# A change to a kernel

A Trainium2 kernel in Tile. Each change is traced through the code before it is run; then its result is given, and at the end why.

## The inputs

From the reference program:

~~~python
D_MODEL = 2048
BATCH = 1
SEQ = 512
DEPTH = 1
DEC_BATCH = 8
DEC_SEQ = 8
PAST_LEN = 2048
PAGE_SIZE = 128
N_BRANCH = 4
BRANCH_W = D_MODEL // 2
A_HD = 64
A_HEADS = BRANCH_W // A_HD
A_DECAY_LORA = 64
A_AAA_LORA = 64
B_HD = 64
B_HEADS = BRANCH_W // B_HD
B_KV_HEADS = B_HEADS // 8
WINDOW = 128
ROPE_THETA = 10000.0
C_HEADS = 8
C_V = BRANCH_W // C_HEADS
C_QK = C_V // 2
C_CONV = 4
D_HEADS = 8
D_QK = BRANCH_W // D_HEADS
D_V = BRANCH_W // D_HEADS
CHUNK = 64
LN_EPS = 1e-5
NEG_INF = -1e30
ALPHA = (2 * DEPTH) ** 0.25
BETA = (8 * DEPTH) ** -0.25
A_COLS = 3 * BRANCH_W + A_DECAY_LORA + A_AAA_LORA
B_COLS = (B_HEADS + 2 * B_KV_HEADS) * B_HD
C_CONV_COLS = 2 * C_HEADS * C_QK
C_COLS = C_CONV_COLS + C_HEADS * C_V + 2 * C_HEADS
D_COLS = D_HEADS * (2 * D_QK + D_V)
MIX_COLS = A_COLS + B_COLS + C_COLS + D_COLS
IN_COLS = MIX_COLS + N_BRANCH * BRANCH_W + N_BRANCH * D_MODEL
kernel_name = 'hybrid_rwkv7_swa_mlstm_retention_step'
_first_inputs = setup_inputs
~~~

The reference program's inputs, by name, type and shape:

~~~text
x_prompt: float32 [1, 512, 2048]
x_sample: float32 [8, 8, 2048]
state_rwkv_S: float32 [1, 8, 16, 64, 64]
state_rwkv_shift: float32 [1, 8, 3200]
cache_swa_k: float32 [1, 8, 128, 2, 64]
cache_swa_v: float32 [1, 8, 128, 2, 64]
state_mlstm_C: float32 [1, 8, 8, 64, 128]
state_mlstm_n: float32 [1, 8, 8, 64]
state_mlstm_m: float32 [1, 8, 8]
state_mlstm_conv: float32 [1, 8, 3, 1024]
state_ret_S: float32 [1, 8, 8, 128, 128]
w_in: float32 [1, 2048, 21904]
a_mu: float32 [1, 3200]
a_w0: float32 [1, 1024]
a_w_up: float32 [1, 64, 1024]
a_a0: float32 [1, 1024]
a_a_up: float32 [1, 64, 1024]
a_k_k: float32 [1, 1024]
a_k_a: float32 [1, 1024]
a_r_k: float32 [1, 16, 64]
a_ln_g: float32 [1, 1024]
a_ln_b: float32 [1, 1024]
b_sinks: float32 [1, 16]
c_conv_w: float32 [1, 4, 1024]
c_conv_b: float32 [1, 1024]
c_i_bias: float32 [1, 8]
c_f_bias: float32 [1, 8]
c_ln_g: float32 [1, 1024]
c_ln_b: float32 [1, 1024]
d_ln_g: float32 [1, 1024]
d_ln_b: float32 [1, 1024]
w_branch: float32 [1, 4, 1024, 2048]
w_out: float32 [1, 2048, 2048]
ln_g: float32 [1, 2048]
ln_b: float32 [1, 2048]
~~~

## The kernel

This version passes the check below. Parts that the changes do not touch are left out, as marked.

~~~python
from contextlib import ExitStack
from types import SimpleNamespace
import numpy as np
import concourse.bass as bass
import concourse.tile as tile
from concourse import mybir
from concourse._compat import with_exitstack
FP32 = mybir.dt.float32
F32R = mybir.dt.float32r
ACTF = mybir.ActivationFunctionType
ALU = mybir.AluOpType
AX = mybir.AxisListType
PSUM = bass.MemoryType.PSUM
NOSYNC = mybir.DependencyInfo(mybir.DependencyClass.NoSync, mybir.DependencyReason.DATA)
DRAM = bass.MemoryType.DRAM
P = 128
D = 2048
SEQ = 512
# ... lines 19 to 36 left out
def _tile_columns():
    cols, at = [], {}
    def add(name, idx):
        at[name] = len(cols)
# ... lines 41 to 58 left out
    for i in range(4):
        for j in range(8):
            blk = perm_b[128 * j:128 * j + 128] if i == 1 else 128 * j + r(128)
            add(f"z{i}_{j}", OFF_Z + 1024 * i + blk)
        for c in range(16):
            add(f"g{i}_{c}", OFF_G + 2048 * i + 128 * c + r(128))
# ... lines 65 to 151 left out
def shift_mix(S, pool, ps, col, out, result):
    V, act, tt, stt = S.V, S.act, S.tt, S.stt
# ... lines 154 to 167 left out
    stt(out[:, 0:SEQ], out[:, 0:SEQ], mu, pa[:, 1:1 + SEQ], ALU.mult, ALU.add)
    stt(os, os, mu, sv[:, :, 1:9], ALU.mult, ALU.add)
    return result
def branch_a(S):
    with S.tc.tile_pool(name="bra", bufs=1) as pool:
# ... lines 173 to 175 left out
        a.ask(1, "kr")
        S.pump(FILL_FIRST)
        a.grams(0)
        for j in range(8):
# ... lines 180 to 182 left out
            if j < 6:
                a.ask(j + 2, "kr")
# ... lines 185 to 187 left out
        S.nc.sync.dma_start(out=S.O["o_shift"], in_=S.oshift)
class RwkvBranch:
    HALF = (slice(0, 64), slice(64, P))
# ... lines 191 to 193 left out
    def __init__(self, S, pool):
        self.S, self.pool = S, pool
# ... lines 196 to 198 left out
        S.shift = pool.tile([P, 25, 8], FP32, name="shift")
        nc.sync.dma_start(out=S.shift, in_=S.I["s_shift"])
        S.oshift = pool.tile([P, 25, 9], FP32, name="oshift")
# ... lines 202 to 213 left out
        for h in range(2):
            r = self.HALF[h]
            S.G.tensor_copy(out=self.Z[r, :, h, self.SLOT_I[h]],
                            in_=S.ident[r, r].unsqueeze(1).to_broadcast([64, 9, 64]))
# ... lines 218 to 228 left out
        S = self.S
# ... lines 230 to 241 left out
    def prepare(self, j):
        S, pool, nc = self.S, self.pool, self.S.nc
        V, G, act, tt, stt, mm, tr, pm = S.V, S.G, S.act, S.tt, S.stt, S.mm, S.tr, S.pm
# ... lines 245 to 248 left out
        V.tensor_scalar(out=kk, in0=k, scalar1=S.par("k_k", j), scalar2=None, op0=ALU.mult)
        act(sq, kk, ACTF.Square)
        S.pump(FILL_SQUARES)
        ps = pm()
# ... lines 253 to 272 left out
        V.tensor_tensor_scan(out=cum, data0=self.rm, data1=s1, initial=0.0, op0=ALU.mult, op1=ALU.add)
# ... lines 274 to 282 left out
        for dst, n, c0, c1 in ((nb, P, 0, 4), (nb4, 64, 4, 5)):
            m = 2 * (c1 - c0)
            V.tensor_copy(out=dst[0:n].rearrange("p (h d) -> p h d", h=m),
                          in_=nr[0:n, 2 * c0:2 * c1].unsqueeze(2).to_broadcast([n, m, 64]))
        S.pump(FILL_NORM)
        for c0, c1 in ((0, 4), (4, 5)):
# ... lines 289 to 292 left out
            ts = slice(0, SEQ) if c0 == 0 else slice(SEQ, T)
# ... lines 294 to 296 left out
        stt(t2, ta, 1.0, kk, ALU.add, ALU.mult)
        tt(kk, kk, s1)
        V.tensor_scalar(out=ta, in0=ta, scalar1=-1.0, scalar2=S.pph[:, 16 + j:17 + j], op0=ALU.add, op1=ALU.mult)
        stt(k, ta, 1.0, k, ALU.add, ALU.mult)
# ... lines 301 to 322 left out
    def invert(self, TT, mu, tu, tmp, m12):
        S, n = self.S, 36 * NG
        act, mm, tr, pm, V = S.act, S.mm, S.tr, S.pm, S.V
        for _ in range(ROWS_BEFORE):
            yield 1
        for i in range(HB - 1):
            a = min(i // NG + 1, NJ)
            w = HB - 1 - i
            S.tt(tmp[0:n, 0:a, 0:w], tu[0:n, 0:a, i:i + 1].to_broadcast([n, a, w]),
                 mu[0:n, i, i + 1:HB].unsqueeze(1).to_broadcast([n, a, w]), eng=S.G)
            S.tt(tu[0:n, 0:a, i + 1:HB], tu[0:n, 0:a, i + 1:HB], tmp[0:n, 0:a, 0:w], ALU.subtract, eng=S.G)
            yield 1
        for _ in range(ROWS_STORE):
            yield 1
        td = S.dpool.tile([36, NJ, NG, HB], FP32, tag="td", name="td", bufs=2)
        S.paced(S.nc.sync.dma_start(out=td.rearrange("c a g t -> g c a t"), in_=tu[0:n]))
        for _ in range(ROWS_LOAD):
# ... lines 340 to 345 left out
        for _ in range(ROWS_AFTER):
            yield 1
        t11, g = self.tile("t11", (9, HB)), self.tile("g12", (9, HB))
        up = (slice(0, HB), slice(64, 64 + HB))
        down = (slice(HB, 64), slice(64 + HB, P))
# ... lines 351 to 358 left out
        for _ in range(ROWS_JOIN):
            yield 1
        ps = [pm() for _ in range(2)]
# ... lines 362 to 364 left out
        two = lambda x: x.rearrange("p c t -> p (c t)")
        act(two(g[down[0]]), ps[0][down[0], 0:9 * HB], scale=-1.0)
        V.tensor_scalar(out=two(g[down[1]]), in0=ps[1][down[1], 0:9 * HB], scalar1=-1.0, scalar2=None, op0=ALU.mult)
        for _ in range(ROWS_JOIN):
            yield 1
        ps = [pm() for _ in range(2)]
# ... lines 371 to 379 left out
        for _ in range(ROWS_JOIN):
            yield 1
    def triangle(self, j):
        S, nc, st = self.S, self.S.nc, self.st[j]
        V, act, tt, mm, pm = S.V, S.act, S.tt, S.mm, S.pm
# ... lines 385 to 387 left out
        for c0, n in ((0, 8), (8, 1)):
            S.pump(FILL_PRODUCTS if c0 == 0 else 1)
            ps = [pm() for _ in range(2)]
# ... lines 391 to 396 left out
            for h in range(2):
                rs = self.HALF[h]
                tt(m1[rs, c0:c0 + n], ps[h][rs, 0:64 * n].rearrange("p (c t) -> p c t", c=n),
                   mk[rs].unsqueeze(1).to_broadcast([64, n, 64]))
# ... lines 401 to 413 left out
        nc.sync.dma_start(out=mu[0:36 * NG].rearrange("p a b -> p (a b)"),
                          in_=m1d.unsqueeze(0).broadcast_to([NG, 36, HB * HB]))
        S.side.append(self.invert(self.TT[j % 2], mu, tu, tmp, m12))
    def grams(self, j):
        S, nc, st = self.S, self.S.nc, self.st[j]
        V, G, act, tt, stt, mm, tr, pm = S.V, S.G, S.act, S.tt, S.stt, S.mm, S.tr, S.pm
# ... lines 420 to 430 left out
        for c0, n in ((0, 4), (4, 4), (8, 1)):
            S.pump(2)
            grams = [pm() for _ in range(2)]
            for c in range(n):
                for h in range(2):
                    rs = self.HALF[h]
                    kr = Z[rs, c0 + c, h, 0::2] if h == 0 else Z[rs, c0 + c, h, 0:2]
                    mm(grams[h][:, c * P:c * P + P], bk[rs, c0 + c].rearrange("p a b -> p (a b)"), kr)
            for h in range(2):
# ... lines 440 to 443 left out
                b1 = lambda x: x.unsqueeze(1).to_broadcast([64, n, 64])
                if n > 1:
                    tt(BN[rs, c0:c0 + n, 1 - self.SLOT_B[h]], pv[rs, :, 1], b1(mk[rs, 2]))
                    dst = Z[ri, c0:c0 + n, h, 0::2] if h == 0 else Z[ri, c0:c0 + n, h, 0:2]
                    tt(dst, pv[ri], mk[ri, 1:3].unsqueeze(1).to_broadcast([64, n, 2, 64]))
# ... lines 449 to 489 left out
    def recur(self, j):
        S, nc, st = self.S, self.S.nc, self.st.pop(j)
        V, G, act, tt, stt, mm, tr, pm = S.V, S.G, S.act, S.tt, S.stt, S.mm, S.tr, S.pm
# ... lines 493 to 496 left out
        e8 = S.eye8.rearrange("p (a b) -> p a b", a=8).unsqueeze(3).to_broadcast([P, 8, 8, 8])
        for s in range(2):
            G.tensor_tensor(out=krm[:, :, s].rearrange("p b (a t) -> p b a t", a=8),
                            in0=st["krs"][:, s].rearrange("p (a t) -> p a t", a=8).unsqueeze(1).to_broadcast([P, 8, 8, 8]),
                            in1=e8, op=ALU.mult)
        yt = self.tile("e0", (9, 64))
        two = lambda x: x.rearrange("p a b -> p (a b)")
# ... lines 504 to 509 left out
        for c in range(8):
# ... lines 511 to 523 left out
            for h in range(2):
                rs, ri = self.HALF[h], self.HALF[1 - h]
                cs = slice(64 * h, 64 * h + 64)
                V.tensor_scalar(out=SV[rs, c + 1, h], in0=py[rs, cs], scalar1=dl[rs, c:c + 1], scalar2=None, op0=ALU.mult)
# ... lines 528 to 542 left out
        mr = S.mrow.unsqueeze(2)
        tt(exp[:, 0], pu[:, 0:64].unsqueeze(1).to_broadcast([P, 8, 64]), mr.to_broadcast([P, 8, 64]))
        for h in range(2):
            ri = self.HALF[1 - h]
            G.tensor_tensor(out=exp[ri, 1], in0=self.Vb[ri, h].unsqueeze(1).to_broadcast([64, 8, 64]),
                            in1=mr[ri].to_broadcast([64, 8, 64]), op=ALU.mult)
# ... lines 549 to 553 left out
        ps = pm()
        mm(ps, self.bbd, exp[:, 0].rearrange("p b v -> p (b v)"), stop=False)
        mm(ps, self.kbd, exp[:, 1].rearrange("p b v -> p (b v)"), start=False)
        so = self.tile("e1")[:, 0:SEQ].rearrange("p (b v) -> p b v", b=8)
        for h in range(2):
            rs = self.HALF[h]
            tt(so[rs], ps[rs].rearrange("p (b v) -> p b v", b=8), S0[rs, :, 64 * h:64 * h + 64], ALU.add)
        tt(so, so, dl[:, 8:16].unsqueeze(2).to_broadcast([P, 8, 64]))
        nc.sync.dma_start(out=S.O["o_rwkv"][j], in_=so)
        bst = self.tile("bst", (9, 6))
        mv = self.tile("bmv", (9, 2))
        for c in range(9):
            V.bn_stats(out=bst[:, c], in_=yt[:, c])
            V.bn_aggr(out=mv[:, c], in_=bst[:, c])
        rs_ = S.rstd(self.pool, mv[:, :, 1], 9)
        tt(yt, yt, mv[:, :, 0:1].to_broadcast([P, 9, 64]), ALU.subtract)
        y = self.tile("e2")
        g, b = S.par("a_g", j), S.par("a_b", j)
        for c0, n in ((0, 4), (4, 4), (8, 1)):
            for h in range(2):
                ri = self.HALF[1 - h]
                tt(self.Yn[ri, 0:n, 64 * h:64 * h + 64], yt[ri, c0:c0 + n],
                   rs_[ri, c0:c0 + n].unsqueeze(2).to_broadcast([64, n, 64]))
            S.pump(FILL_OUT if c0 == 0 else 3)
            ps = pm()
            for c in range(n):
                tr(ps[:, c * P:c * P + P], self.Yn[:, c], S.ident)
            pv = ps[:, 0:n * P].rearrange("p (c s t) -> p c s t", c=n, s=2)
            for h in range(2):
                rs = self.HALF[h]
                act(y[rs, c0 * 64:c0 * 64 + n * 64].rearrange("p (c t) -> p c t", c=n), pv[rs, :, 1 - h], ACTF.Identity,
                    scale=g[rs], bias=b[rs])
        tt(y, y, st["bo"], ALU.add)
        S.finish_y(0, j, y)
def branch_b(S):
    nc, V, mm, tr, act, tt, stt, pm = S.nc, S.V, S.mm, S.tr, S.act, S.tt, S.stt, S.pm
    with S.tc.tile_pool(name="brb", bufs=1) as pool:
        cos, sin = S.const(pool, "cos64"), S.const(pool, "sin64")
        mask = S.const(pool, "bmask")
        mask_s = S.const(pool, "bmask_s").rearrange("p (b k) -> p b k", b=8)
        ck = pool.tile([P, 8, P], FP32, name="ck")
        nc.sync.dma_start(out=ck, in_=S.I["s_ck"])
        cv = pool.tile([P, 8, P], FP32, name="cvc")
        nc.sync.dma_start(out=cv, in_=S.I["s_cv"])
        nc.sync.dma_start(out=S.O["o_ck"], in_=S.I["s_ck2"][:, DS:P])
        nc.sync.dma_start(out=S.O["o_cv"], in_=S.I["s_cv2"][:, DS:P])
        def values(ps):
            vc = pool.tile([P, T], FP32, name="bvc")
            act(S.two(vc), S.flat(ps))
            return vc
        def ask(j):
            if j < 8:
                S.ask(f"b_q{j}", lambda ps: rope(S, pool, ps, cos, sin, 32, "bqr", 3))
        S.ask("b_k", lambda ps: rope(S, pool, ps, cos, sin, 32, "bkr"))
        S.ask("b_v", values)
        ask(0)
        ask(1)
        kr = S.need("b_k")
        nc.sync.dma_start(out=S.O["o_kn"], in_=kr)
        vc = S.need("b_v")
        nc.sync.dma_start(out=S.O["o_vn"], in_=vc)
        vt = pool.tile([P, 4, P], FP32, name="bvt")
        vts = pool.tile([64, P], FP32, name="bvts")
        S.pump(2)
        p1, p2 = pm(), pm()
        for c in range(4):
            tr(p1[:, c * P:c * P + P], vc[:, c * P:c * P + P], S.ident)
        tr(p2[0:64, 0:P], vc[:, SEQ:], S.ident)
        act(vt, p1.rearrange("p (c d) -> p c d", c=4))
        act(vts, p2[0:64, 0:P])
        qs = pool.tile([P, 8, 64], FP32, name="bqs")
        kh, kl = pool.tile([P, SEQ], F32R, name="bkh"), pool.tile([P, SEQ], F32R, name="bkl")
        S.split(kh, kl, kr[:, 0:SEQ])
        def scores(j):
            qr = S.need(f"b_q{j}")
            if j == 0:
                S.pump(12)
            ask(j + 2)
            V.tensor_copy(out=qs[:, j], in_=qr[:, SEQ:])
            qh = pool.tile([P, SEQ], F32R, tag="bqh", name="bqh", bufs=2)
            ql = pool.tile([P, SEQ], F32R, tag="bql", name="bql", bufs=2)
            S.split(qh, ql, qr[:, 0:SEQ])
# ... lines 636 to 655 stand in the diff
            tt(nm, nm, sk, ALU.max)
            V.tensor_scalar(out=nm, in0=nm, scalar1=-1.0, scalar2=None, op0=ALU.mult)
            den = pool.tile([P, 4, 2], FP32, tag="bden", name="bden", bufs=2)
            sm = pool.tile([P, 4, 2], FP32, tag="bsm", name="bsm", bufs=2)
            for n in range(4):
                for e in range(2):
                    act(s[:, n, e], s[:, n, e], ACTF.Exp, bias=nm[:, n, e:e + 1], accum_out=sm[:, n, e:e + 1])
            tt(den, sk, nm, ALU.add)
            act(den, den, ACTF.Exp)
            tt(den, den, sm, ALU.add)
            V.reciprocal(out=den, in_=den)
            for e in range(2):
                tt(s[:, :, e], s[:, :, e], den[:, :, e:e + 1].to_broadcast([P, 4, 256]), eng=S.G)
            return s
# ... lines 670 to 678 stand in the diff
                    act(pt[:, e, half, n0:4], ps[:, n0 * P:512].rearrange("p (n q) -> p n q", q=P))
            S.pump(4)
            ps = pm()
            for n in range(4):
                for e in range(2):
                    rs = slice(64 * e, 64 * e + 64)
                    cs = slice(n * P, n * P + P)
                    if n:
                        mm(ps[rs, cs], vt[:, n - 1, rs], pt[:, e, 0, n], stop=False)
                    mm(ps[rs, cs], vt[:, n, rs], pt[:, e, 1, n], start=(n == 0))
            y = pool.tile([P, SEQ], FP32, tag="by", name="by", bufs=2)
            act(y, ps)
            nc.sync.dma_start(out=S.yd[1, :, j, 0:SEQ], in_=y)
        before = scores(0)
        S.pump(13)
        for j in range(8):
            after = scores(j + 1) if j < 7 else None
            S.pump(8 if j < 7 else 13)
            outputs(j, before)
            before = after
        s = pool.tile([P, 4, 2, 256], FP32, tag="bs", name="bss", bufs=2).rearrange("p a b c -> p (a b c)")
        s = s[:, 0:8 * 192].rearrange("p (b k) -> p b k", b=8)
        for b in range(8):
            S.pump(1)
            for e in range(2):
                rs = slice(64 * e, 64 * e + 64)
                ps = pm()
                q = pool.tile([P, 8, 8], FP32, tag="bqb", name="bqb", bufs=4)
                V.tensor_copy(out=q[rs], in_=qs[rs, :, b * 8:b * 8 + 8])
                q = q[rs].rearrange("p j t -> p (j t)")
                mm(ps[rs, 0:P], q, ck[rs, b])
                mm(ps[rs, P:192], q, kr[rs, SEQ:])
                stt(s[rs, b], ps[rs, 0:192], 0.125, mask_s[rs, b], ALU.mult, ALU.add)
        nm = pool.tile([P, 8], FP32, name="bnms")
        V.tensor_reduce(out=nm, in_=s, op=ALU.max, axis=AX.X)
        sink = S.par("sink_s")
        V.tensor_scalar(out=nm, in0=nm, scalar1=sink, scalar2=-1.0, op0=ALU.max, op1=ALU.mult)
        den = pool.tile([P, 8], FP32, name="bdens")
        sm = pool.tile([P, 8], FP32, name="bsms")
        for b in range(8):
            act(s[:, b], s[:, b], ACTF.Exp, bias=nm[:, b:b + 1], accum_out=sm[:, b:b + 1])
        act(den, nm, ACTF.Exp, bias=sink)
        tt(den, den, sm, ALU.add)
        V.reciprocal(out=den, in_=den)
        tt(s, s, den.unsqueeze(2).to_broadcast([P, 8, 192]))
        S.pump(16)
        pt = pool.tile([P, 2, 2, 4, P], FP32, tag="bpt", name="bpts", bufs=2).rearrange("p a b c d -> p (a b c) d")[:, 0:8]
        ptn = pool.tile([64, 8, P], FP32, name="bptn")
        for b0 in range(0, 8, 4):
            ps, pn = pm(), pm()
            for b in range(4):
                tr(ps[:, b * P:b * P + P], s[:, b0 + b, 0:P], S.ident)
                tr(pn[0:64, b * P:b * P + P], s[:, b0 + b, P:192], S.ident)
            act(pt[:, b0:b0 + 4], ps.rearrange("p (b q) -> p b q", b=4))
            act(ptn[:, b0:b0 + 4], pn[0:64].rearrange("p (b q) -> p b q", b=4))
        S.pump(2)
        ps = pm()
        for b in range(8):
            for e in range(2):
                rs = slice(64 * e, 64 * e + 64)
                mm(ps[rs, b * 64:b * 64 + 64], cv[:, b, rs], pt[:, b, rs], stop=False)
                mm(ps[rs, b * 64:b * 64 + 64], vts[:, rs], ptn[:, b, rs], start=False)
        ys = pool.tile([P, 8, 8, 8], FP32, name="bys")
        act(ys.rearrange("p j b t -> p b j t"), ps.rearrange("p (b j t) -> p b j t", b=8, j=8))
        nc.sync.dma_start(out=S.yd[1, :, :, SEQ:], in_=ys.rearrange("p j b t -> p j (b t)"))
def gate_rows(S, pool, dpool):
    nc, V, A, act, tt, stt, mm, pm = S.nc, S.V, S.A, S.act, S.tt, S.stt, S.mm, S.pm
    lo = pool.tile([64, T], FP32, tag="glo", name="glo")
    gt = pool.tile([64, T], FP32, tag="ggt", name="ggt")
    def finish(ps):
        act(S.two(lo), S.flat(ps)[64:P])
        tt(S.two(gt), S.flat(ps)[0:64], S.two(lo), ALU.add)
    S.ask("c_g", finish)
    S.need("c_g")
    n = 8
    def row(name):
        return pool.tile([n, T], FP32, tag="g_" + name, name="g_" + name)
    def samp(t):
        return t[:, SEQ:].rearrange("p (b t) -> p b t", b=8)
    li, xf, ab = row("r1"), row("r2"), row("r3")
    act(li, gt[0:8], ACTF.Identity, bias=S.par("gbias", 0, slice(0, 8)))
    act(xf, gt[32:40], ACTF.Identity, bias=S.par("gbias", 1, slice(32, 40)))
# ... lines 761 to 769 left out
    V.tensor_tensor_scan(out=F, data0=rm, data1=lf, initial=0.0, op0=ALU.mult, op1=ALU.add)
# ... lines 771 to 783 left out
    for c in range(4):
        cs = slice(c * P, c * P + P)
# ... lines 786 to 788 left out
    tt(samp(sc), samp(fm), m0.unsqueeze(2).to_broadcast([n, 8, 8]), ALU.add)
    tt(samp(wj), samp(lm), samp(fm)[:, :, 7:8].to_broadcast([n, 8, 8]), ALU.add)
# ... lines 791 to 813 left out
    with S.tc.tile_pool(name="brc0", bufs=1) as pool0:
        with S.tc.tile_pool(name="gates", bufs=1) as gp:
# ... lines 816 to 818 left out
def branch_c_heads(S, fmd, scd, cols):
    nc, V, mm, act, tt, stt, pm = S.nc, S.V, S.mm, S.act, S.tt, S.stt, S.pm
    with S.tc.tile_pool(name="brc", bufs=1, reuse_waits="tile") as pool:
# ... lines 822 to 824 left out
        def conv(j, ps):
# ... lines 826 to 836 left out
            for n in range(4):
                yield
                wn = w[:, n * 8 + j:n * 8 + j + 1]
                if n == 0:
                    V.tensor_scalar(out=c[:, 0:SEQ], in0=e[:, 0:SEQ], scalar1=wn, scalar2=b, op0=ALU.mult, op1=ALU.add)
                    V.tensor_scalar(out=cs, in0=es[:, :, 0:8], scalar1=wn, scalar2=b, op0=ALU.mult, op1=ALU.add)
                else:
                    stt(c[:, 0:SEQ], e[:, n:n + SEQ], wn, c[:, 0:SEQ], ALU.mult, ALU.add)
                    stt(cs, es[:, :, n:n + 8], wn, cs, ALU.mult, ALU.add)
# ... lines 846 to 848 left out
            stt(c, th, 1.0, c, ALU.add, ALU.mult)
            return c
        values = {}
        def ask(j):
            S.ask(f"c_q{j}", lambda ps: conv(j, ps), 256)
            S.ask(f"c_k{j}", lambda ps: conv(4 + j, ps), 256)
            values[j] = [pool.tile([P, T], FP32, tag="vc", name="vc", bufs=4) for _ in range(2)]
# ... lines 856 to 858 left out
        for j in range(4):
# ... lines 860 to 889 left out
            for c in range(5):
                n = P if c < 4 else 64
                src = p1[:, c * P:c * P + P] if c < 4 else p2[0:64, 0:P]
                stt(kt[0:n, c].rearrange("p (e d) -> p e d", e=2), src.rearrange("p (e d) -> p e d", e=2), 0.0625,
                    wj[0:n, c].unsqueeze(2).to_broadcast([n, 2, 64]))
# ... lines 895 to 897 left out
            tt(qm.rearrange("p b (a t) -> p b a t", a=8),
               qd[:, SEQ:].rearrange("p (a t) -> p a t", a=8).unsqueeze(1).to_broadcast([P, 8, 8, 8]),
               eye8.unsqueeze(3).to_broadcast([P, 8, 8, 8]))
            km = pool.tile([64, 8, P], FP32, tag="km", name="km", bufs=1)
            tt(km, kt[0:64, 4].unsqueeze(1).to_broadcast([64, 8, P]), S.mrow[0:64].unsqueeze(2).to_broadcast([64, 8, P]))
# ... lines 903 to 906 left out
            for e in range(2):
                h = 2 * j + e
                rs = slice(64 * e, 64 * e + 64)
                wt = pool.tile([P, 5, P], FP32, tag="wt", name="wt", bufs=2)
                at = pool.tile([P, 5, P], FP32, tag="at", name="at", bufs=2)
                o = pool.tile([P, 5, 129], FP32, tag="o", name="o", bufs=2)
                p1 = pm()
                for c in range(4):
                    cs = slice(c * P, c * P + P)
# ... lines 916 to 926 left out
                for c in range(4):
                    cs = slice(c * P, c * P + P)
# ... lines 929 to 936 left out
                    if c:
                        stt(cn[c][rs], cn[c - 1][rs], scb[rs, c * P + P - 1:c * P + P], pst[rs, 0:129], ALU.mult, ALU.add)
# ... lines 939 to 948 left out
                V.tensor_scalar(out=den, in0=d, scalar1=-1.0, scalar2=None, op0=ALU.mult)
# ... lines 950 to 954 left out
            tt(cn0, cn0, scl.to_broadcast([P, 8, 129]))
            for b0 in range(0, 8, 2):
                pst = pm()
                for b in range(b0, b0 + 2):
                    for e in range(2):
                        rs = slice(64 * e, 64 * e + 64)
# ... lines 961 to 966 left out
def rope(S, pool, ps, cos, sin, half, name, bufs=2):
# ... lines 968 to 980 left out
    S.tt(sw, sw, sin, eng=S.G)
# ... lines 982 to 984 left out
def rope_rows(S, pool, src, cos, sin, half, name):
# ... lines 986 to 992 left out
    for _ in range(LOADED):
# ... lines 994 to 1001 left out
def branch_d(S):
    nc, V, mm, act, tt, stt, pm = S.nc, S.V, S.mm, S.act, S.tt, S.stt, S.pm
    with S.tc.tile_pool(name="brd", bufs=1) as pool:
# ... lines 1005 to 1017 left out
        for h in range(8):
            qr, kr, vc = S.need(f"d_q{h}"), S.need(f"d_k{h}"), vcs.pop(h)
# ... lines 1020 to 1023 left out
            tt(qd[:, 0:SEQ].rearrange("p (c t) -> p c t", c=4), qr[:, 0:SEQ].rearrange("p (c t) -> p c t", c=4),
               dq[:, h].unsqueeze(1).to_broadcast([P, 4, P]))
            tt(qd[:, SEQ:].rearrange("p (c t) -> p c t", c=8), qr[:, SEQ:].rearrange("p (c t) -> p c t", c=8),
               dq[:, h, 0:8].unsqueeze(1).to_broadcast([P, 8, 8]))
            kt = pool.tile([P, 5, P], FP32, tag="kt", name="kt", bufs=2)
            vt = pool.tile([P, 5, P], FP32, tag="vt", name="vt", bufs=2)
            for src, dst, key in ((kr, kt, True), (vc, vt, False)):
# ... lines 1031 to 1042 left out
            at = pool.tile([P, 4, P], FP32, tag="at", name="at", bufs=2)
            p1 = pm()
            for c in range(4):
                cs = slice(c * P, c * P + P)
                mm(p1[:, cs], kr[:, cs], qr[:, cs])
            tt(at, p1.rearrange("p (c t) -> p c t", c=4), ddec[:, h].unsqueeze(1).to_broadcast([P, 4, P]))
            ats = pool.tile([64, 64], FP32, tag="ats", name="ats", bufs=2)
            p2 = pm()
            mm(p2[0:64, 0:64], kr[:, SEQ:], qr[:, SEQ:])
# ... lines 1052 to 1055 left out
            for c in range(4):
                cs = slice(c * P, c * P + P)
# ... lines 1058 to 1065 left out
                if c:
                    stt(new, st, GAM128[h], pst[:, 0:P], ALU.mult, ALU.add)
# ... lines 1068 to 1075 left out
            tt(qm.rearrange("p b (a t) -> p b a t", a=8),
               qd[:, SEQ:].rearrange("p (a t) -> p a t", a=8).unsqueeze(1).to_broadcast([P, 8, 8, 8]),
               eye8.unsqueeze(3).to_broadcast([P, 8, 8, 8]))
# ... lines 1079 to 1084 left out
            tt(km, kt[0:64, 4].unsqueeze(1).to_broadcast([64, 8, P]), S.mrow[0:64].unsqueeze(2).to_broadcast([64, 8, P]))
            for b4 in range(2):
# ... lines 1087 to 1090 left out
                stt(sv, sv, GAM8[h], pst.rearrange("p (b v) -> p b v", b=4), ALU.mult, ALU.add)
            nc.sync.dma_start(out=S.O["o_ret"][h], in_=s0)
            head_out(S, pool, o, 3, h, "d")
def head_out(S, pool, o, i, h, which, den=None):
    nc, V, act, pm = S.nc, S.V, S.act, S.pm
# ... lines 1096 to 1112 left out
    for c in range(5):
        n = P if c < 4 else 64
        V.tensor_scalar(out=o[0:n, c, 0:P], in0=o[0:n, c, 0:P], scalar1=mv[0:n, c, 0:1], scalar2=r[0:n, c:c + 1],
                        op0=ALU.subtract, op1=ALU.mult)
# ... lines 1117 to 1126 left out
def input_forms(S, pool, keep, seven, t1):
    act, tt = S.act, S.tt
    for k in range(8):
        x = pool.tile([P, 2, T], FP32, tag="xs2", name="xs2")
        S.paced(S.nc.sync.dma_start(out=x, in_=S.I["xT"][:, k::8]))
        for _ in range(3):
# ... lines 1133 to 1146 left out
class Seven:
    def __init__(self, S, seven, t1, spool, evpool, jobs):
        self.S, self.seven, self.t1, self.spool, self.ev = S, seven, t1, spool, evpool
        self.units, self.before, self.after, self.ready = [], {}, {}, {}
# ... lines 1151 to 1162 left out
    def form(self, name, k):
        S, f = self.S, self.seven
# ... lines 1165 to 1168 left out
        ts = slice(half * SPL, half * SPL + SPL)
        return S.xh[k][:, ts], S.xl[k][:, ts]
    def first_form(self, q):
        S = self.S
# ... lines 1173 to 1182 left out
        S = self.S
# ... lines 1184 to 1191 left out
    def close(self, s, key, name, parts):
        def f():
            S = self.S
            out = s[key] = S.zpool.tile([P, T], FP32, tag="zs", name="zs", bufs=2)
            for t0, t1, src in parts():
# ... lines 1197 to 1200 left out
                if name[0] == "z":
                    S.stt(out[:, t0:t1], out[:, t0:t1], 1.0, src, ALU.add, ALU.mult)
        return f
    def store(self, s, key, name):
        def f():
# ... lines 1206 to 1208 left out
            else:
                i, j = (int(v) for v in name[1:].split("_"))
# ... lines 1211 to 1214 left out
        S, s, u = self.S, {}, len(self.units)
        at, before, after = self.at, self.before, self.after
# ... lines 1217 to 1220 left out
        def add(u0, out, a, b, op, new=False):
# ... lines 1222 to 1253 left out
        S, s, u = self.S, {}, len(self.units)
        at, before, after = self.at, self.before, self.after
        at(before, u - 5, self.load(s, "A11", name, 0, S.wpool, "raw", 3))
        at(before, u - 4, self.load(s, "A12", name, 1, S.wpool, "raw", 3))
        for src, both in (("A11", (("X", "B11"), ("W", "T1"))), ("A12", (("W", "B22"), ("X", "B21")))):
# ... lines 1259 to 1267 left out
    def split(self, u):
        if 0 <= u < len(self.units):
            s, src, g, _ = self.units[u]
# ... lines 1271 to 1280 left out
        S = self.S
# ... lines 1282 to 1303 left out
def hybrid_kernel(ctx: ExitStack, tc: tile.TileContext, I, O):
    nc = tc.nc
    PE = nc.tensor
# ... lines 1307 to 1339 left out
    def pm(name="pm"):
        return psm.tile([P, 512], FP32, tag="pm", name=name)
    def stt(out, in0, scalar, in1, op0=ALU.mult, op1=ALU.mult):
        V.scalar_tensor_tensor(out=out, in0=in0, scalar=scalar, in1=in1, op0=op0, op1=op1)
    def tt(out, in0, in1, op=ALU.mult, eng=None):
# ... lines 1345 to 1348 left out
        PE.matmul(out=out, lhsT=lhsT, rhs=rhs, start=start, stop=stop)
    ordered = InOrder(PE)
    def mm(out, lhsT, rhs, start=True, stop=True, **k):
        ordered.matmul(out=out, lhsT=lhsT, rhs=rhs, start=start, stop=stop, **k)
# ... lines 1353 to 1356 left out
    def split(hi, lo, src, scale=None):
# ... lines 1358 to 1360 left out
        else:
            act(hi, src, scale=scale)
            stt(lo, src, scale, hi.bitcast(FP32), ALU.mult, ALU.subtract)
    early = {}
    def load_early(name, k0):
        raw = wpool.tile([P, 8, P], FP32, tag="raw", name="raw", bufs=3)
        nc.sync.dma_start(out=raw, in_=I["wi"][AT[name]][:, k0:k0 + 8])
        early[AT[name], k0] = raw
# ... lines 1369 to 1410 left out
        ps = psd.tile([P, 2, 512], FP32, tag="d", name="psd")
# ... lines 1412 to 1422 left out
        for ps in dense_steps(src, nk, hi, lo, spl):
            pass
        return ps
    def gate_steps():
        yield None
        ps = psd.tile([P, 2, 512], FP32, tag="d", name="psd")
        for k0 in range(0, 16, 8):
            raw = wpool.tile([P, 8, P], FP32, tag="raw", name="raw", bufs=3)
            nc.sync.dma_start(out=raw, in_=I["wg"][:, k0:k0 + 8])
            for q in range(0, 8, 4):
# ... lines 1433 to 1437 left out
                for k in range(4):
                    kk = k0 + q + k
# ... lines 1440 to 1476 left out
    def pump(n):
        for _ in range(n):
            finishing[:] = [f for f in finishing if step_finish(*f)]
            if side and next(side[0], None) is None:
                side.pop(0)
            if not current:
                start()
            if not current:
                return
            c = current[0]
            ps = next(c[2])
            c[3] -= 1
            if c[3] == AHEAD and len(current) == 1:
                start()
            if c[3] == 0:
                for _ in c[2]:
                    pass
                current.pop(0)
                end(c[0], c[1], ps)
    def duet():
        jobs = [asked.pop(0) for _ in range(2)]
# ... lines 1498 to 1500 left out
        for both in zip(*steps):
            pass
        for job, ps in zip(jobs, both):
# ... lines 1504 to 1523 left out
    V.tensor_scalar(out=pph[:, 0:16], in0=pp[:, PP["w0"]:PP["w0"] + 16], scalar1=0.5, scalar2=None, op0=ALU.mult)
    V.tensor_scalar(out=pph[:, 16:24], in0=pp[:, PP["k_a"]:PP["k_a"] + 8], scalar1=0.5, scalar2=None, op0=ALU.mult)
    mhalf = p1pool.tile([P, 16], FP32, name="mhalf")
    V.memset(mhalf, -0.5)
    def par(name, j=0, rows=slice(0, P)):
# ... lines 1529 to 1532 left out
    def finish_z(i, j):
        def f(ps):
            zs = zpool.tile([P, T], FP32, tag="zs", name="zs", bufs=2)
            act(two(zs), flat(ps), ACTF.Tanh, scale=0.5)
            stt(two(zs), two(zs), 1.0, flat(ps), ALU.add, ALU.mult)
            for _ in range(STORE):
# ... lines 1539 to 1541 left out
    def finish_g(i, j):
        def f(ps):
            gs = zpool.tile([P, T], FP32, tag="zs", name="zs", bufs=2)
            act(two(gs), flat(ps), ACTF.Tanh, scale=0.5)
            for _ in range(STORE):
# ... lines 1547 to 1550 left out
    def finish_v(n):
        def f(ps):
            vs = zpool.tile([P, T], FP32, tag="zs", name="vs", bufs=2)
            act(two(vs), flat(ps))
            for _ in range(STORE):
# ... lines 1556 to 1559 left out
    work += [(f"z{i}_{j}", finish_z(i, j), SPL) for i in range(4) for j in range(8)]
    work += [(f"g{i}_{c}", finish_g(i, c), SPL) for i in ORDER for c in range(16)]
    def finish_y(i, j, y):
        nc.sync.dma_start(out=yd[i, :, j], in_=y)
    def rstd(pool, var, n, rows=slice(0, P), tag="rstd"):
# ... lines 1565 to 1568 left out
    S = SimpleNamespace(**{k: v for k, v in locals().items() if k != "ctx"})
# ... lines 1570 to 1596 left out
    ys = [([], []) for _ in range(4)]
# ... lines 1598 to 1622 left out
    def finish_wb(n, c):
        def f(pb):
            th = gates.pop((n, c))
            if n == 0:
                stt(two(merged[c]), two(th), 1.0, flat(pb), ALU.add, ALU.mult)
            else:
                stt(two(th), two(th), 1.0, flat(pb), ALU.add, ALU.mult)
                tt(merged[c], merged[c], th, ALU.add)
            if n == 3:
# ... lines 1632 to 1634 left out
                for dst, t0, t1 in ((lo[:, 0:SEQ], 0, SEQ), (h[:, T:], SEQ, T)):
                    stt(dst, merged[c][:, t0:t1], 0.5, h[:, t0:t1].bitcast(FP32), ALU.mult, ALU.subtract)
# ... lines 1637 to 1654 left out
    work = [(f"w{n}_{c}", finish_wb(n, c), SPL) for n in range(4) for c in range(16)]
    branch_steps.update((f"w{n}_{c}", wb_steps(n, c)) for n in range(4) for c in range(16))
# ... lines 1657 to 1675 left out
    for c in range(4):
        cs = slice(c * 512, c * 512 + 512)
        pieces = []
        for k0 in range(0, 16, 2):
            raw = wpool.tile([P, 8, P], FP32, tag="raw", name="raw", bufs=3)
            nc.sync.dma_start(out=raw.rearrange("p (a b) c -> p a (b c)", a=2), in_=I["wo"][c, :, k0:k0 + 2])
            for q in range(2):
                if k0 + q < 12:
                    wh = w3.tile([P, 512], F32R, tag=f"w3h{k0 + q}", name="w3h")
                    wl = w3.tile([P, 512], F32R, tag=f"w3l{k0 + q}", name="w3l")
                elif k0 + q == 12:
# ... lines 1687 to 1703 left out
        for m, (t0, n) in enumerate(toks):
# ... lines 1705 to 1714 left out
            stt(r[:, cs], r[:, cs], ALPHA, ps[0:n], ALU.mult, ALU.add)
# ... lines 1716 to 1724 left out
            rs = p3.tile([P, 2], FP32, tag="rs", name="rs", bufs=2)[0:n]
# ... lines 1726 to 1731 left out
            for i in (3, 0, 1, 2):
                hs = slice(512 * i, 512 * i + 512)
# ... lines 1734 to 1738 left out
                else:
                    stt(r[:, hs], r[:, hs], mv[:, 0:1], g, ALU.subtract, ALU.mult)
                    stt(r[:, hs], r[:, hs], rs[:, 1:2], b, ALU.mult, ALU.add)
# ... lines 1742 to 1772 left out
    for at, c in ((0, gi), (32, gf), (64, gi), (96, gf)):
# ... lines 1774 to 1837 left out
~~~

## The check

Each version is built for the chip and then run in the instruction-level simulator with its race detector on. The run must end, and the outputs must be finite and agree with the reference within bounds. A version can fail by a data race, a semaphore race, a deadlock, NaN or inf, wrong values, a read of memory that it has not written, or a refusal by the build. The simulator fills memory that was never written with NaN and refuses most reads of bytes that still belong to an earlier tile. Tile gives a tile its slot at its first write; tiles of one tag take their slots in the order in which the code first writes them, while other ready work may be reordered; a deadlock over slots is found when the kernel is built.

## Change 1, to the kernel above

~~~diff
--- before.py
+++ after.py
@@ -636,20 +636,27 @@
             sink = S.pp[:, PP["sink"]:PP["sink"] + 16].rearrange("p (e j) -> p e j", e=2)[:, :, j]
             s = pool.tile([P, 4, 2, 256], FP32, tag="bs", name="bs", bufs=2)
             V.memset(s[:, 0, :, 0:P], NEG)
-            for n in range(4):
-                k0 = 0 if n else P
-                S.pump(1)
+            for n0 in (0, 2):
+                S.pump(2)
+                banks = [pm().rearrange("p (n k) -> p n k", n=2) for _ in range(2)]
+                for n in (n0, n0 + 1):
+                    k0 = 0 if n else P
+                    qc, kc = slice(n * P, n * P + P), slice(n * P - P + k0, n * P + P)
+                    for e in range(2):
+                        rs = slice(64 * e, 64 * e + 64)
+                        ps = banks[e][:, n - n0]
+                        if n:
+                            mm(ps, qh[rs, qc], kh[rs, kc], stop=False)
+                            mm(ps, qh[rs, qc], kl[rs, kc], start=False, stop=False)
+                            mm(ps, ql[rs, qc], kh[rs, kc], start=False)
+                        else:
+                            mm(ps[:, k0:256], qr[rs, qc], kr[rs, kc])
                 for e in range(2):
-                    rs = slice(64 * e, 64 * e + 64)
-                    ps = pm()
-                    qc, kc = slice(n * P, n * P + P), slice(n * P - P + k0, n * P + P)
-                    if n:
-                        mm(ps[:, 0:256], qh[rs, qc], kh[rs, kc], stop=False)
-                        mm(ps[:, 0:256], qh[rs, qc], kl[rs, kc], start=False, stop=False)
-                        mm(ps[:, 0:256], ql[rs, qc], kh[rs, kc], start=False)
+                    if n0:
+                        stt(s[:, 2:4, e], banks[e], 0.125, mask.unsqueeze(1).to_broadcast([P, 2, 256]), ALU.mult, ALU.add)
                     else:
-                        mm(ps[:, k0:256], qr[rs, qc], kr[rs, kc])
-                    stt(s[:, n, e, k0:256], ps[:, k0:256], 0.125, mask[:, k0:256], ALU.mult, ALU.add)
+                        stt(s[:, 0, e, P:256], banks[e][:, 0, P:256], 0.125, mask[:, P:256], ALU.mult, ALU.add)
+                        stt(s[:, 1, e], banks[e][:, 1], 0.125, mask, ALU.mult, ALU.add)
             nm = pool.tile([P, 4, 2], FP32, tag="bnm", name="bnm", bufs=2)
             V.tensor_reduce(out=nm, in_=s, op=ALU.max, axis=AX.X)
             sk = sink.unsqueeze(1).to_broadcast([P, 4, 2])
@@ -670,9 +677,9 @@
         def outputs(j, s):
             pt = pool.tile([P, 2, 2, 4, P], FP32, tag="bpt", name="bpt", bufs=2)
             for e in range(2):
+                S.pump(2)
                 for half in range(2):
                     n0 = 1 - half
-                    S.pump(1)
                     ps = pm()
                     for n in range(n0, 4):
                         tr(ps[:, n * P:n * P + P], s[:, n, e, half * P:half * P + P], S.ident)
~~~

### Trace

1. The diff, hunk by hunk.
- Hunk 1, `scores`: the loop over four `n` becomes `for n0 in (0, 2)`. Each trip takes two tiles of tag "pm", `banks[0]` and `banks[1]`, each viewed as [128, 2, 256] fp32. Two query blocks now share one tile. `S.pump(1)` four times becomes `S.pump(2)` twice. Eight `stt` per call become six, two of them 3-D over `s[:, 2:4, e]` with a broadcast `mask`.
- Hunk 2, `outputs`: `S.pump(1)` per `half` becomes `S.pump(2)` per `e`. No tile, shape or index changes.

2. Shapes. `pm()` returns `psm.tile([P, 512], FP32, tag="pm")`, 2048 bytes per partition, one bank. `banks[e][:, 0]` is columns 0..255 and `banks[e][:, 1]` is columns 256..511. Indices by hand, P = 128:
- n=0: k0=128, qc=0:128, kc=slice(0, 128), output `ps[:, 128:256]`, 128 columns.
- n=1: k0=0, qc=128:256, kc=0:256, output bank columns 256..511.
- n=2: qc=256:384, kc=128:384, columns 0..255 of a new tile.
- n=3: qc=384:512, kc=256:512, columns 256..511; the end 512 equals SEQ, the width of `kh`.
The expressions for `qc` and `kc` are unchanged. Every output lies inside one bank, and its width equals the width of `kc`.

3. Does a second `start=True` in one bank destroy a partial sum? The Trainium skill, "PSUM — Partial Sum Buffer", states that a first matmul clears the written-bits of the whole bank on the quadrants it writes, leaves the data in place, and that matmuls start and complete in program order. Its warning concerns two groups open at once in one bank. The order for n0=2, through `ordered.matmul`:
- n=2, e=0: three matmuls into banks[0] columns 0..255, flags start, none, stop. The group closes.
- n=2, e=1: the same into banks[1].
- n=3, e=0: start into banks[0] columns 256..511. The bits of columns 0..255 clear and the finished sum stays. The next two matmuls address only 256..511, whose bits the start has just set, so they add.
- n=3, e=1: the same in banks[1].
No matmul returns to columns 0..255 after the clear. For n0=0 the n=0 matmul has the defaults `start=True, stop=True`, so it is complete before n=1 starts in that bank. The body of `InOrder` is left out. The printed flags leave one group at a time open per bank.

4. Do two row tiles write one bank? `rs = slice(64 * e, 64 * e + 64)` sets the operand start partition to 0 for e=0 and 64 for e=1, which are different row tiles. The same page states that row tiles may not write one bank at once. The line `ps = banks[e][:, n - n0]` indexes the bank by `e`: every write to banks[0] uses rows 0..63 and every write to banks[1] uses rows 64..127. Both tiles are live together, so they hold different banks. The neighbours on TensorE at the switch from e=0 to e=1 therefore land in different banks.

5. Does slot reuse bring the other row tile into a bank? A new "pm" tile takes a slot only after the earlier tile's release, which follows its `stt` reads, and those follow its matmuls. A write from rows 64..127 into a recycled bank is thus ordered behind the VectorE read of the earlier contents.

6. Are unwritten PSUM bytes read? For n0=0, columns 0..127 of each bank are never written. The reads are `banks[e][:, 0, P:256]`, columns 128..255, written by the n=0 matmul, and `banks[e][:, 1]`, columns 256..511, written by n=1. Neither touches 0..127. For n0=2 the read is `banks[e]` whole, columns 0..511, written by n=2 and n=3. The reads all stand after the `for n` loop, so no VectorE read of a bank is traced between matmuls into it, and the read-after-write on the tile orders them.

7. Is `s` fully written before `V.tensor_reduce(out=nm, in_=s, ...)`? `s` is [128, 4, 2, 256].
- `V.memset(s[:, 0, :, 0:P], NEG)`: n=0, both e, columns 0..127.
- `stt(s[:, 0, e, P:256], ...)`: n=0, columns 128..255.
- `stt(s[:, 1, e], ...)`: n=1, all 256.
- `stt(s[:, 2:4, e], ...)`: n=2 and 3, all 256.
Per partition: 256 + 256 + 512 + 1024 = 2048 = 4·2·256. The regions are disjoint.

8. Operands of the new 3-D `stt`. The output `s[:, 2:4, e]` is [128, 2, 256] with step 512 on the middle dim. `banks[e]` is [128, 2, 256] in PSUM with step 256, so index 0 (n=2) goes to `s[:, 2, e]` and index 1 (n=3) to `s[:, 3, e]`. `mask.unsqueeze(1).to_broadcast([P, 2, 256])` has step 0 on the middle dim. The old lines read `mask[:, 0:256]` for n of 1 to 3, so each block gets the same values as before. One tensor input comes from PSUM and one from SBUF, which meets the limit of one PSUM input per VectorE instruction; the scalar 0.125 is an immediate. Each operand has two free dims, and partitions come from dim 0 only.

9. Width of `mask`. `stt(s[:, 1, e], banks[e][:, 1], 0.125, mask, ...)` and the broadcast use `mask` unsliced, so it must be exactly 256 wide. The table behind `S.const(pool, "bmask")` is left out; the printed uses of `mask` reach column 256 and never beyond.

10. Slots of tag "pm". Two tiles are now live together per `n0` trip. The `bufs` of `psm` is left out. With two slots: banks[0] takes one at its first matmul, banks[1] takes the other, and all matmuls of the trip finish without a third. The `stt` reads need only `s`, which has had its slot since the memset, and then both tiles release. `S.pump(2)` precedes `banks = [...]`, so nothing pumped is traced between allocation and release. With one slot the order banks[0], banks[1], banks[0] would lock. The printed `grams = [pm() for _ in range(2)]` writes `grams[h]` alternately over `c` and `h` before any read, which already requires two slots. The count of "pm" tiles per `scores` falls from 8 to 4.

11. Pump counts. In `scores`, 4·1 before and 2·2 after. In `outputs`, 2·2·1 before and 2·2 after. `pump(n)` is `for _ in range(n)`, so the sequence of background steps is identical, and the totals at `S.need(f"b_q{j}")`, `ask(j + 2)` and every later `S.pump` are unchanged. Only the position among foreground instructions moves. In hunk 2 each `ps = pm()` is still written by `tr` and read by `act` before the next is taken. A data dependency is not lost by this move, since the background steps write no tile that the foreground instructions they cross use, and read none that those write.

12. Space and waits. No SBUF tile is added, and the hunks contain no explicit semaphore or manual dependency.

13. Weighing. The riskiest new access is the `start=True` matmul of n=3 (and n=1) into a bank that holds a finished, unread block; the nesting of `for e` inside `for n` with the group closed by `mm(ps, ql[rs, qc], kh[rs, kc], start=False)` closes it, and `banks[e]` closes the row-tile conflict. What remains is the unseen width of `mask` and the unseen `bufs` of `psm`, both consistent with the printed uses. The version is expected to pass.

Verdict before the run: it passes the check (chance of passing: 90 in 100).

### Result

The version passed the check. It also gave the right result on a Trainium2 chip.

## Why change 1 passed

A near version failed with a data race:

~~~text
PsumBankConflict: PSUM bank conflict (core 0): PE WRITE(pm_12504) and the earlier PE WRITE(pm_12504) both use PSUM bank 4, partitions 0-31, and nothing orders them: the earlier instruction is PE instruction #7456 and engine PE is only synchronized with PE instructions through #7389. PSUM collision: two Tensor Engine matmuls from different row tiles (stationary operands at SBUF partitions 0 and 64, tiling mode 64x128) write the same PSUM bank quadrant (partitions 0-127 and 0-127) without ordering. The PE array runs different row tiles of one tiling mode concurrently; on trn2 this is NRT error 1004 (PSUM_COLLISION) at 4 or more fp32 columns per matmul and silently wrong sums at 1-2 columns.
[cut]
~~~

From that version to this one:

~~~diff
--- before.py
+++ after.py
@@ -637,20 +637,25 @@
             s = pool.tile([P, 4, 2, 256], FP32, tag="bs", name="bs", bufs=2)
             V.memset(s[:, 0, :, 0:P], NEG)
-            for n in range(4):
-                k0 = 0 if n else P
-                if n % 2 == 0:
-                    S.pump(2)
-                ps = pm().rearrange("p (e k) -> p e k", e=2)
+            for n0 in (0, 2):
+                S.pump(2)
+                banks = [pm().rearrange("p (n k) -> p n k", n=2) for _ in range(2)]
+                for n in (n0, n0 + 1):
+                    k0 = 0 if n else P
+                    qc, kc = slice(n * P, n * P + P), slice(n * P - P + k0, n * P + P)
+                    for e in range(2):
+                        rs = slice(64 * e, 64 * e + 64)
+                        ps = banks[e][:, n - n0]
+                        if n:
+                            mm(ps, qh[rs, qc], kh[rs, kc], stop=False)
+                            mm(ps, qh[rs, qc], kl[rs, kc], start=False, stop=False)
+                            mm(ps, ql[rs, qc], kh[rs, kc], start=False)
+                        else:
+                            mm(ps[:, k0:256], qr[rs, qc], kr[rs, kc])
                 for e in range(2):
-                    rs = slice(64 * e, 64 * e + 64)
-                    qc, kc = slice(n * P, n * P + P), slice(n * P - P + k0, n * P + P)
-                    if n:
-                        mm(ps[:, e], qh[rs, qc], kh[rs, kc], stop=False)
-                        mm(ps[:, e], qh[rs, qc], kl[rs, kc], start=False, stop=False)
-                        mm(ps[:, e], ql[rs, qc], kh[rs, kc], start=False)
+                    if n0:
+                        stt(s[:, 2:4, e], banks[e], 0.125, mask.unsqueeze(1).to_broadcast([P, 2, 256]), ALU.mult, ALU.add)
                     else:
-                        mm(ps[:, e, k0:256], qr[rs, qc], kr[rs, kc])
-                stt(s[:, n, :, k0:256], ps[:, :, k0:256], 0.125,
-                    mask[:, k0:256].unsqueeze(1).to_broadcast([P, 2, 256 - k0]), ALU.mult, ALU.add)
+                        stt(s[:, 0, e, P:256], banks[e][:, 0, P:256], 0.125, mask[:, P:256], ALU.mult, ALU.add)
+                        stt(s[:, 1, e], banks[e][:, 1], 0.125, mask, ALU.mult, ALU.add)
             nm = pool.tile([P, 4, 2], FP32, tag="bnm", name="bnm", bufs=2)
             V.tensor_reduce(out=nm, in_=s, op=ALU.max, axis=AX.X)
~~~

The change puts two score blocks in one PSUM bank, and the choice of which two decides the case. With `rs = slice(64 * e, 64 * e + 64)`, the operands start at partition 0 for e=0 and 64 for e=1, two row tiles. The rule stands in the Trainium skill, "PSUM — Partial Sum Buffer": different row tiles may not access one bank at once, and software must keep them apart. The message agrees.

The near version took one tile per `n`, `ps = pm().rearrange("p (e k) -> p e k", e=2)`, and wrote `ps[:, e]`, so both row tiles wrote one bank back to back. The message names one tile, `pm_12504`, for both writes, bank 4, stationary operands at partitions 0 and 64. It prints no source line, so it does not show which `n` the pair belongs to. Disjoint columns did not help.

Here `ps = banks[e][:, n - n0]` picks the bank by `e` and packs by `n`, so each bank sees one row tile, as the per-`e` `ps = pm()` ensured in the original. The second `start=True` in a bank clears the earlier block's bits and not its data, after the earlier group has closed: with the single n=0 matmul for n0=0, and with `mm(ps, ql[rs, qc], kh[rs, kc], start=False)` for n0=2.

The trace in hindsight. The forecast was right. Step 4 decided it: `banks[e]` gives each row tile its own bank, the very point on which the near version failed. Step 3 closed the second risk, the repeated `start=True` in one bank. Step 13 names only the matmul that closes the group before n=3; before n=1 the single n=0 matmul closes it, as step 3 says. Three steps rested on left-out lines: step 3 on the body of `InOrder`, step 9 on the width of `bmask`, step 10 on the `bufs` of `psm`. The pass settles them for this run: the build accepted the unsliced `mask`, found no deadlock over "pm" slots, and the values agreed. The chip run, separately, gave the right result.

To carry over. When several matmul outputs are packed into one PSUM tile, list the operand start partition and the tiling mode of every matmul writing that tile: writes from different row tiles of one tiling mode to the same PSUM bank quadrant need separate banks or an explicit order. Then check that each accumulation group closes before the next `start=True` in that bank.
